# A change to a kernel

A Trainium2 kernel in Tile for eight cores. Each change is traced through the code before it is run; then its result is given, and at the end why.

## The inputs

From the reference program:

~~~python
D_MODEL = 1024
BATCH = 1
SEQ = 512
DEPTH = 1
GRID_W = 64
CTX_LEN = 256
HEAD_DIM = 64
ROPE_THETA = 10000.0
NORM_EPS = 1e-6
Q_BLOCK = 128
DIFF_HEADS = 4
DIFF_V_DIM = 2 * HEAD_DIM
DIFF_WIDTH = DIFF_HEADS * DIFF_V_DIM
GQA_Q_HEADS = 8
GQA_KV_HEADS = 2
GQA_GROUP = GQA_Q_HEADS // GQA_KV_HEADS
GQA_WIDTH = GQA_Q_HEADS * HEAD_DIM
MIX_WIDTH = DIFF_WIDTH + GQA_WIDTH
GQA_KV_WIDTH = GQA_KV_HEADS * HEAD_DIM
IN_COLS = 3 * DIFF_WIDTH + GQA_WIDTH + 2 * GQA_KV_WIDTH
_IN_SPLITS = (DIFF_WIDTH, 2 * DIFF_WIDTH, 3 * DIFF_WIDTH,
              3 * DIFF_WIDTH + GQA_WIDTH, 3 * DIFF_WIDTH + GQA_WIDTH + GQA_KV_WIDTH)
PEER_HEADS = 8
PEER_N_KEYS = 128
PEER_N_EXPERTS = PEER_N_KEYS * PEER_N_KEYS
PEER_QUERY_DIM = 256
PEER_HALF = PEER_QUERY_DIM // 2
PEER_TOPK = 16
PEER_CHUNK = 128
kernel_name = "hymba_diffattn_gqa_peer_dit"
_drawn_inputs = setup_float32
def setup_float32(seed: int = 0) -> dict:
    key = jax.random.key(0)
    ks = jax.random.split(key, 24)
    D = D_MODEL
    nrm = lambda k, shape, s: jax.random.normal(k, shape, jnp.float32) * s
    return {
        "x": nrm(ks[0], (BATCH, SEQ, D), 1.0),
        "c": nrm(ks[1], (BATCH, D), 1.0),
        "ctx": nrm(ks[2], (BATCH, CTX_LEN, D), 1.0),
        "c_ctx": nrm(ks[3], (D,), 1.0),
        "w_mod": nrm(ks[4], (DEPTH, D, 6 * D), 0.5 * D ** -0.5),
        "b_mod": nrm(ks[5], (DEPTH, 6 * D), 0.01),
        "norm1_g": 1.0 + nrm(ks[6], (DEPTH, D), 0.02),
        "norm2_g": 1.0 + nrm(ks[7], (DEPTH, D), 0.02),
        "w_in": nrm(ks[8], (DEPTH, D, IN_COLS), D ** -0.5),
        "w_out": nrm(ks[9], (DEPTH, MIX_WIDTH, D), MIX_WIDTH ** -0.5),
        "diff_lq1": nrm(ks[10], (DEPTH, HEAD_DIM), 0.1),
        "diff_lk1": nrm(ks[11], (DEPTH, HEAD_DIM), 0.1),
        "diff_lq2": nrm(ks[12], (DEPTH, HEAD_DIM), 0.1),
        "diff_lk2": nrm(ks[13], (DEPTH, HEAD_DIM), 0.1),
        "diff_subln_g": 1.0 + nrm(ks[14], (DEPTH, DIFF_V_DIM), 0.02),
        "gqa_q_norm_g": 1.0 + nrm(ks[15], (DEPTH, HEAD_DIM), 0.02),
        "gqa_k_norm_g": 1.0 + nrm(ks[16], (DEPTH, HEAD_DIM), 0.02),
        "peer_wq": nrm(ks[17], (DEPTH, D, PEER_HEADS * PEER_QUERY_DIM), D ** -0.5),
        "peer_subkeys": nrm(ks[18], (DEPTH, PEER_HEADS, 2, PEER_N_KEYS, PEER_HALF), PEER_HALF ** -0.5),
        "peer_u": nrm(ks[19], (DEPTH, PEER_N_EXPERTS, D), D ** -0.5),
        "peer_v": nrm(ks[20], (DEPTH, PEER_N_EXPERTS, D), (PEER_HEADS * PEER_TOPK) ** -0.5),
        "final_norm_g": 1.0 + nrm(ks[21], (D,), 0.02),
    }
def setup_float32(seed=0):
    import zlib
    import numpy as np
    out = dict(_drawn_inputs(seed))
    spreads = {}
    factors = {'b_mod': 5.908,
     'norm1_g': 8.0,
     'norm2_g': 8.0,
     'diff_lq1': 8.0,
     'diff_lq2': 4.989,
     'diff_subln_g': 8.0,
     'gqa_q_norm_g': 8.0,
     'gqa_k_norm_g': 8.0,
     'peer_wq': 3.715,
     'peer_subkeys': 3.704,
     'peer_u': 4.157,
     'peer_v': 3.704,
     'final_norm_g': 2.743}
    for name, (base, spread) in spreads.items():
        noise = np.random.default_rng([zlib.crc32(name.encode()), seed]).standard_normal(out[name].shape)
        drawn = base * np.exp(spread * noise) if base else spread * noise
        out[name] = __import__('jax').numpy.asarray(drawn.astype(out[name].dtype))
    for name, factor in factors.items():
        out[name] = (out[name] * factor).astype(out[name].dtype)
    return out
def setup_inputs():
    return {k: jnp.asarray(v).astype(jnp.bfloat16) for k, v in setup_float32(0).items()}
~~~

## The kernel

This version passes the check below.

~~~python
import contextlib
import math
import ml_dtypes
import numpy as np
import concourse.bass as bass
from concourse import mybir
BF = mybir.dt.bfloat16
F16 = mybir.dt.float16
F32 = mybir.dt.float32
U32 = mybir.dt.uint32
I32 = mybir.dt.int32
AF = mybir.ActivationFunctionType
OP = mybir.AluOpType
AX = mybir.AxisListType
EPS = 1e-6
LIMIT = 171008
KEEP = ("x1T", "h2", "gfr", "qT", "wq")
def input_shard_spec():
    eight = ("core_a", "core_b", "hbm")
    return {
        "peer_wq": (None, None, eight),
        "peer_subkeys": (None, eight, None, None, None),
        "peer_u": (None, eight, None),
        "peer_v": (None, eight, None),
    }
def _rope_tables():
    half = 16
    freqs = 10000.0 ** (-np.arange(half, dtype=np.float32) / half)
    n = np.arange(512)
    rows, cols = n // 64, n % 64
    cos = np.zeros((512, 64), np.float32)
    sin = np.zeros((512, 64), np.float32)
    for axis, pos in enumerate((rows, cols)):
        ang = pos.astype(np.float32)[:, None] * freqs[None, :].astype(np.float32)
        c, s = np.cos(ang), np.sin(ang)
        cos[:, axis * 32 : axis * 32 + 16] = c
        cos[:, axis * 32 + 16 : axis * 32 + 32] = c
        sin[:, axis * 32 : axis * 32 + 16] = -s
        sin[:, axis * 32 + 16 : axis * 32 + 32] = s
    tab = np.stack([cos, sin], 0).reshape(2, 4, 128, 64)
    tab = np.stack([tab * 0.125, tab], 0)
    return np.ascontiguousarray(tab.transpose(3, 0, 1, 2, 4)).reshape(128, 1024).astype(np.float32)
def kernel(tc, ins, outs):
    nc = tc.nc
    V, S, P, T, SY = nc.vector, nc.scalar, nc.gpsimd, nc.tensor, nc.sync
    out = outs[0]
    rope_d = nc.inline_tensor(_rope_tables(), name="rope_tab")
    blk = np.kron(np.eye(16, dtype=np.float32), np.ones((8, 8), np.float32))
    rsel = np.zeros((128, 8, 128), np.float32)
    for p in range(128):
        for g in range(8):
            rsel[p, g, (p % 16) * 8 + g] = 1.0
    iota = np.tile(np.arange(128, dtype=np.float32), (128, 1))
    iota16 = np.tile(np.repeat(np.arange(16, dtype=np.float32), 16), (128, 1))
    eye = np.eye(128, dtype=np.float32)
    cst = np.concatenate([eye, blk], axis=1)
    cst_d = nc.inline_tensor(np.ascontiguousarray(cst), name="cst_tab")
    bcst = np.concatenate([eye, iota16, rsel.reshape(128, 1024), iota], axis=1).astype(ml_dtypes.bfloat16)
    bcst_d = nc.inline_tensor(np.ascontiguousarray(bcst), name="bcst_tab")
    with contextlib.ExitStack() as st:
        cp = st.enter_context(tc.sbuf_pool(name="cp", bufs=1))
        fx = st.enter_context(tc.sbuf_pool(name="fx", bufs=1))
        wk = st.enter_context(tc.sbuf_pool(name="wk", bufs=2))
        ps = st.enter_context(tc.psum_pool(name="ps", bufs=1))
        def bank(shape, dt, name, tag="b"):
            return ps.tile(shape, dt, name=name, tag=tag, bufs=2)
        def bank2(name):
            return ps.tile([128, 1024], F32, name=name, tag="s2", bufs=2)
        held, freed = [], []
        def big(shape, dt, name):
            size = -(-int(np.prod(shape[1:])) * mybir.dt.size(dt) // 32) * 32
            if size <= 600 or name in KEEP:
                return fx.tile(shape, dt, name=name)
            spots = {0, LIMIT - size} | {b for _, b, _ in held} | {a - size for a, _, _ in held if a >= size}
            spots |= {e for pair in freed for e in pair}
            best = None
            for lo in spots:
                hi = lo + size
                if hi > LIMIT or any(a < hi and lo < b for a, b, _ in held):
                    continue
                age = max([n + 1 for n, (a, b) in enumerate(freed) if a < hi and lo < b], default=0)
                key = (age, lo if size > 2100 else -lo, lo)
                if best is None or key < best:
                    best = key
            assert best is not None, (name, size, sorted(held))
            lo = best[2]
            held.append((lo, lo + size, name))
            return cp.tile(shape, dt, name=name, offset=lo)
        def done(*names):
            for n in names:
                for h in [x for x in held if x[2] == n]:
                    held.remove(h)
                    freed.append(h[:2])
        mod1 = big([128, 8, 4], F32, "mod1")
        mod2 = big([128, 8, 4], F32, "mod2")
        oR = big([128, 768], F16, "oR")
        hT = [big([128, 8, 256], F16, f"hT{i}") for i in range(2)]
        cr = [big([128, 3, 16], BF, f"cr{q}") for q in range(4)]
        Gr = [big([128, 8, 256], BF, f"Gr{q}") for q in range(4)]
        pr = [[big([128, 512], BF, f"pr{q}{h}") for h in range(2)] for q in range(4)]
        yr = [big([128, 1024], BF, f"yr{q}") for q in range(4)]
        shared = [mod1[:], mod2[:], oR[:], hT[0][:], hT[1][:]] + [t[:] for t in cr + Gr + sum(pr, []) + yr]
        cc = st.enter_context(tc.collective(replica_groups=[list(range(8))], shared_outs=shared, sems=25))
        sem = list(cc.sems)
        def send(dst, src, i, **kw):
            inc = cc.remote_dma_broadcast_einops(dst, src, remote_sem=sem[i], **kw)
            cc.wait_inc(sem[i], inc, acquire=[dst])
        ms = tc.manual_schedule()
        ms.__enter__()
        S.preload_act_table_set("natural_log_exp_and_others")
        pid = SY.partition_id()
        rows = big([81, 128], BF, "rows")
        S.dma_start(out=rows[0:8, :], in_=ins["c"][0].rearrange("(k p) -> k p", p=128))
        S.dma_start(out=rows[8:16, :], in_=ins["c_ctx"][:].rearrange("(k p) -> k p", p=128))
        bcst_t = big([128, 1536], BF, "bcst_t")
        S.dma_start(out=bcst_t[:, 0:128], in_=bcst_d[:, 0:128])
        wm1 = big([128, 8, 256], BF, "wm1")
        SY.dma_start(out=wm1[:], in_=ins["w_mod"][0].rearrange("(k p) n -> p k n", p=128)[:, :, bass.ds(pid * 256, 256)])
        xn = [big([128, 2, 1024], BF, f"xn{i}") for i in range(3)]
        P.dma_start(out=rows[16:64, :], in_=ins["b_mod"][0].rearrange("(k p) -> k p", p=128))
        P.dma_start(out=rows[64:72, :], in_=ins["norm1_g"][0].rearrange("(k p) -> k p", p=128))
        SY.dma_start(out=xn[0][:], in_=ins["ctx"][0].rearrange("(q p) d -> p q d", p=128))
        x_src = ins["x"][0].rearrange("(q p) d -> p q d", p=128)
        SY.dma_start(out=xn[1][:, 0, :], in_=x_src[:, 0, :])
        idb = bcst_t[:, 0:128]
        iofx = bcst_t[:, 128:384].rearrange("p (a k) -> p a k", a=16)
        rselb = bcst_t[:, 384:1408].rearrange("p (g f) -> p g f", g=8)
        ones = big([128, 128], BF, "ones")
        P.memset(ones[:], 1.0)
        epst = big([128, 1], F32, "epst")
        P.memset(epst[:], EPS)
        QL = big([128, 4, 2, 128], F16, "QL")
        P.memset(QL[:], 0.0)
        def rsqrt_mean(dst, src, n):
            S.activation(dst, src, AF.Ln, scale=1.0 / n, bias=epst[: dst.shape[0], :])
            S.activation(dst, dst, AF.Exp, scale=-0.5)
        rp = bank([128, 16], BF, "rp")
        T.transpose(rp[:], rows[0:16, :], idb[0:16, 0:16])
        cols = big([128, 81], F32, "cols")
        sg = big([128, 16], F32, "sg")
        V.tensor_scalar_max(sg[:], rp[:], -80.0)
        S.activation(sg[:], sg[:], AF.Exp, scale=-1.0)
        V.tensor_scalar_add(sg[:], sg[:], 1.0)
        V.reciprocal(sg[:], sg[:])
        V.tensor_mul(sg[:], sg[:], rp[:])
        CV = big([128, 8, 2, 2], F16, "CV")
        sgv = sg[:].rearrange("p (w k) -> p k w", w=2)
        V.tensor_copy(CV[:, :, 0, :], sgv)
        V.tensor_sub(CV[:, :, 1, :], sgv, CV[:, :, 0, :])
        mps = bank([128, 2, 2, 2], F32, "mps")
        for j in range(2):
            for k in range(8):
                T.matmul(mps[:, j, :, :], lhsT=wm1[:, k, j * 128 : (j + 1) * 128], rhs=CV[:, k, :, :], start=(k == 0), stop=(k == 7))
        mine1 = big([128, 4], F32, "mine1")
        V.tensor_reduce(mine1[:].rearrange("p (j w) -> p j w", j=2), mps[:].rearrange("p j h w -> p j w h"), axis=AX.X, op=OP.add)
        send(mod1[:], mine1[:], 0, repeat="R p f -> S p R f")
        done("wm1")
        wi = big([128, 8, 448], BF, "wi")
        w_in = ins["w_in"][0].rearrange("(k p) n -> p k n", p=128)
        V.tensor_copy(wi[:, 0, 0:1], mine1[:, 0:1])
        rope = big([128, 2, 2, 4, 64], F32, "rope")
        rope_src = rope_d[:, :].rearrange("p (g a q d) -> p g a q d", g=2, a=2, q=4)
        gqk = big([128, 2, 64], BF, "gqk")
        for lo, n, off in ((0, 64, pid * 64 + 512), (64, 64, (pid // 4) * 64 + 2048), (128, 64, pid * 64), (192, 64, pid * 64 + 1536),
                           (256, 128, (pid // 2) * 128 + 1024), (384, 64, (pid // 4) * 64 + 2176)):
            SY.dma_start(out=wi[:, :, lo : lo + n], in_=w_in[:, :, bass.ds(off, n)])
            if lo == 192:
                SY.dma_start(out=rope[:, 1], in_=rope_src[:, 1])
                SY.dma_start(out=gqk[:, 0, :], in_=ins["gqa_q_norm_g"][0].partition_broadcast(128))
                SY.dma_start(out=gqk[:, 1, :], in_=ins["gqa_k_norm_g"][0].partition_broadcast(128))
            if lo == 64:
                SY.dma_start(out=xn[1][:, 1, :], in_=x_src[:, 1, :])
                SY.dma_start(out=xn[2][:], in_=x_src[:, 2:4, :])
        idh = big([128, 128], F16, "idh")
        V.tensor_copy(idh[:], idb)
        SY.dma_start(out=rope[:, 0], in_=rope_src[:, 0])
        wm2 = big([128, 8, 512], BF, "wm2")
        for i in range(2):
            SY.dma_start(out=wm2[:, 4 * i : 4 * i + 4, :],
                         in_=ins["w_mod"][0].rearrange("(k p) n -> p k n", p=128)[:, 4 * i : 4 * i + 4, bass.ds(pid * 512 + 2048, 512)])
        SY.dma_start(out=rows[72:80, :], in_=ins["norm2_g"][0].rearrange("(k p) -> k p", p=128))
        SY.dma_start(out=rows[80:81, :], in_=ins["diff_subln_g"][:, :])
        lamv = big([128, 4, 64], BF, "lamv")
        for i, n in enumerate(("diff_lq1", "diff_lk1", "diff_lq2", "diff_lk2")):
            SY.dma_start(out=lamv[:, i, :], in_=ins[n][0].partition_broadcast(128))
        xo = big([64, 1024], BF, "xo")
        xrr = ins["x"][0].rearrange("(q r t) d -> q r t d", q=4, r=8)
        for q in range(4):
            SY.dma_start(out=xo[q * 16 : (q + 1) * 16, :], in_=xrr[q, bass.ds(pid, 1), :, :].rearrange("r t d -> (r t) d"))
        skn = big([128, 2, 128], BF, "skn")
        SY.dma_start(out=skn[:], in_=ins["peer_subkeys"][0, 0].rearrange("a n d -> n a d"))
        fgr = big([8, 128], BF, "fgr")
        SY.dma_start(out=fgr[:], in_=ins["final_norm_g"][:].rearrange("(k p) -> k p", p=128))
        wo = big([128, 8, 1024], BF, "wo")
        for i in range(4):
            SY.dma_start(out=wo[:, 2 * i : 2 * i + 2, :], in_=ins["w_out"][0].rearrange("(k p) n -> p k n", p=128)[:, 2 * i : 2 * i + 2, :])
        wq = big([128, 8, 256], BF, "wq")
        SY.dma_start(out=wq[:], in_=ins["peer_wq"][0].rearrange("(k p) n -> p k n", p=128))
        cst_t = big([128, 256], F32, "cst_t")
        SY.dma_start(out=cst_t[:], in_=cst_d[:, :])
        SY.dma_start(out=bcst_t[:, 128:1536], in_=bcst_d[:, 128:1536])
        idf = cst_t[:, 0:128]
        blk8 = cst_t[:, 128:256]
        xT = big([128, 8, 768], BF, "xT")
        ss = big([128, 6], F32, "ss")
        rs = big([128, 6], F32, "rs")
        def sq(q):
            junk = wk.tile([128, 1024], BF, name="junk", bufs=1)
            S.activation(junk[:], xn[q // 2][:, q % 2, :], AF.Square, accum_out=ss[:, q : q + 1])
        def xtrans(q):
            xp = bank([128, 8, 128], BF, "xp", tag="u")
            for k in range(8):
                T.transpose(xp[:, k, :], xn[q // 2][:, q % 2, k * 128 : (k + 1) * 128], idb)
            return xp
        def xcopy(q, xp, copy):
            copy(xT[:, :, q * 128 : (q + 1) * 128], xp[:])
        def gram(dst, q):
            for k in range(8):
                xq = xT[:, k, q * 128 : (q + 1) * 128]
                T.matmul(dst, lhsT=xq, rhs=xq, start=(k == 0), stop=(k == 7))
        def diag(q, src):
            junkd = wk.tile([128, 128], BF, name="junkd", bufs=1)
            V.scalar_tensor_tensor(junkd[:], src, 1.0, idb, op0=OP.mult, op1=OP.mult, accum_out=ss[:, q : q + 1])
        def ln_mean(dst, src):
            S.activation(dst, src, AF.Ln, scale=1.0 / 1024, bias=epst[:])
        xcopy(0, xtrans(0), V.tensor_copy)
        sq(0)
        sq(1)
        xcopy(1, xtrans(1), S.copy)
        rp2 = bank([128, 72], BF, "rp2")
        T.transpose(rp2[:], rows[0:72, :], idb[0:72, 0:72])
        V.tensor_copy(cols[:, 16:72], rp2[:, 16:72])
        bm = cols[:, 16:64]
        n1 = cols[:, 64:72]
        xp2 = xtrans(2)
        M1 = mod1[:].rearrange("p r f -> p (r f)").rearrange("p (c w) -> p c w", w=2)
        A = big([128, 8, 2], F32, "A")
        AH = big([128, 8, 2], F32, "AH")
        AL = big([128, 8, 2], F32, "AL")
        B = big([128, 8, 2], F32, "B")
        SH = big([128, 8, 2, 2], F16, "SH")
        bc2 = lambda t: t.unsqueeze(2).to_broadcast([128, 8, 2])
        V.tensor_add(A[:], M1[:, 8:16, :], bc2(bm[:, 8:16]))
        V.tensor_add(B[:], M1[:, 0:8, :], bc2(bm[:, 0:8]))
        V.scalar_tensor_tensor(A[:], A[:], 1.0, bc2(n1), op0=OP.add, op1=OP.mult)
        V.tensor_copy(SH[:, :, :, 0], B[:])
        V.tensor_scalar_mul(AL[:], A[:], 2097153.0)
        V.tensor_sub(SH[:, :, :, 1], B[:], SH[:, :, :, 0])
        V.tensor_sub(AH[:], AL[:], A[:])
        V.tensor_sub(AH[:], AL[:], AH[:])
        V.tensor_sub(AL[:], A[:], AH[:])
        FH = [big([128, 8, 128], F16, f"FH{i}") for i in range(3)]
        FL = [big([128, 8, 128], F16, f"FL{i}") for i in range(3)]
        FV = [big([128, 8, 192], F16, f"FV{i}") for i in range(2)]
        def fold_hi(i, c0, w, ks):
            for k in ks:
                V.tensor_scalar_mul(FH[i][:, k, :], wi[:, k, c0 : c0 + 128], AH[:, k, w : w + 1])
        def fold_act(i, c0, w, ks):
            for k in ks:
                S.activation(FL[i][:, k, :], wi[:, k, c0 : c0 + 128], AF.Copy, scale=AL[:, k, w : w + 1])
        def fold(i, c0, w):
            fold_hi(i, c0, w, range(8))
            for k in range(0, 8, 2):
                V.tensor_scalar_mul(FL[i][:, k, :], wi[:, k, c0 : c0 + 128], AL[:, k, w : w + 1])
            fold_act(i, c0, w, range(1, 8, 2))
        shp = bank([128, 4, 2, 2], F32, "shp")
        shs = big([128, 4, 2], F32, "shs")
        shx = big([128, 2, 4, 2], F16, "shx")
        shb_k = big([128, 2, 128], F32, "shb_k")
        shb_v = big([128, 512], F32, "shb_v")
        COL = (0, 128, 256, 320)
        def shift(b0, b1):
            for b in range(b0, b1):
                for k in range(8):
                    T.matmul(shp[:, b, :, :], lhsT=wi[:, k, COL[b] : COL[b] + 128], rhs=SH[:, k, :, :], start=(k == 0), stop=(k == 7))
        def shift_evac(b0, b1):
            V.tensor_reduce(shs[:, b0:b1, :], shp[:, b0:b1, :, :], axis=AX.X, op=OP.add)
            V.tensor_copy(shx[:, 0, b0:b1, :], shs[:, b0:b1, :])
            V.tensor_sub(shx[:, 1, b0:b1, :], shs[:, b0:b1, :], shx[:, 0, b0:b1, :])
        def spread(dst, parts):
            for w, b, o in parts:
                i0 = 64 if b == 3 else 0
                for a in range(2):
                    T.matmul(dst[:, o : o + 128 - i0], lhsT=shx[:, a, b, w : w + 1].to_broadcast([128, 128]), rhs=idh[:, i0:128], start=(a == 0), stop=(a == 1))
        fold(1, 0, 1)
        xcopy(2, xp2, S.copy)
        del xp2
        def keep_warm(n, rhs, lhsT):
            warm = bank([128, 512], F32, "warm", tag="s2")
            for _ in range(n):
                T.matmul(warm[:], lhsT=lhsT, rhs=rhs, start=True, stop=True)
        keep_warm(2, xn[0][:, 0, 0:512], idb)
        shift(0, 1)
        xp3 = xtrans(3)
        xcopy(3, xp3, V.tensor_copy)
        del xp3
        fold(0, 0, 0)
        CT = big([128, 2, 4, 2, 64], F32, "CT")
        ST = big([128, 2, 4, 2, 64], F32, "ST")
        gkf = big([128, 2, 2, 64], F32, "gkf")
        P.tensor_copy(gkf[:, 0, :, :], gqk[:])
        gv = gqk[:].rearrange("p g (a h i) -> p g a h i", a=2, h=2)
        gs = gkf[:, 1, :, :].rearrange("p g (a h i) -> p g a h i", a=2, h=2)
        for g in range(2):
            P.tensor_copy(gs[:, g, :, 0, :], gv[:, g, :, 1, :])
            P.tensor_copy(gs[:, g, :, 1, :], gv[:, g, :, 0, :])
        for g in (1, 0):
            P.tensor_copy(CT[:, g, :, 0, :], rope[:, g, 0, :, :])
            P.tensor_copy(ST[:, g, :, 0, :], rope[:, g, 1, :, :])
            P.tensor_mul(CT[:, g, :, 1, :], rope[:, g, 0, :, :], gkf[:, 0, g : g + 1, :].to_broadcast([128, 4, 64]))
            P.tensor_mul(ST[:, g, :, 1, :], rope[:, g, 1, :, :], gkf[:, 1, g : g + 1, :].to_broadcast([128, 4, 64]))
        def fold_v(w, k0, k1):
            P.tensor_mul(FV[w][:, k0:k1, :], wi[:, k0:k1, 256:448], A[:, k0:k1, w].unsqueeze(2).to_broadcast([128, k1 - k0, 192]))
        done("xn0", "xn1", "xn2", "rope")
        Y = big([128, 2, 4, 2, 64], F32, "Y")
        Yc = big([128, 2, 2, 64], F32, "Yc")
        VV = big([128, 6, 192], F16, "VV")
        ssg = big([128, 10], F32, "ssg")
        rsg = big([128, 10], F32, "rsg")
        Z = big([128, 2, 4, 2, 64], F32, "Z")
        t2 = big([128, 2, 4, 2, 64], F32, "t2")
        sqc = big([128, 2, 64], F32, "sqc")
        QH = big([128, 4, 2, 2, 64], F16, "QH")
        KN = big([128, 6, 2, 2, 64], F16, "KN")
        KT = [big([128, 768], F16, f"KT{hd}") for hd in range(2)]
        QHT = [big([128, 2, 512], F16, f"QT{hd}") for hd in range(2)]
        PK, PQ, PV = [None] * 2, [None] * 2, [None] * 3
        def project(dst, q, parts):
            for n_, W_ in enumerate(parts):
                for k in range(8):
                    T.matmul(dst, lhsT=xT[:, k, q * 128 : (q + 1) * 128], rhs=W_[:, k, :],
                             start=(n_ == 0 and k == 0), stop=(n_ == len(parts) - 1 and k == 7))
        fh = lambda t: t.rearrange("p h d -> p (h d)")
        def split_k(sl, Zk, E=V):
            S.copy(KN[:, sl, :, 0, :], Zk)
            E.tensor_sub(KN[:, sl, :, 1, :], Zk, KN[:, sl, :, 0, :])
        def trans_k(lo, n, copy):
            kp = bank([128, 2, n * 128], F16, "kp", tag="u")
            for hd in range(2):
                for j in range(n):
                    T.transpose(kp[:, hd, j * 128 : (j + 1) * 128], KN[:, lo + j, hd, :, :].rearrange("p a d -> p (a d)"), idh[:])
            for hd in range(2):
                (copy or (S.copy if hd else V.tensor_copy))(KT[hd][:, lo * 128 : (lo + n) * 128], kp[:, hd, :])
        def split_q_hi(sl):
            zf = Z[:, 0, sl, :, :].rearrange("p q h d -> p (q h) d")
            qh = QH[:, sl, :, :, :].rearrange("p q h a d -> p (q h) a d")
            for a in range(2):
                S.copy(qh[:, :, a, :], zf)
        def split_q_lo(sl):
            V.tensor_sub(QL[:, sl, :, 0:64], Z[:, 0, sl, :, :], QH[:, sl, :, 0, :])
        def trans_q(a):
            qps = []
            for hd in range(2):
                qp = bank([128, 2, 256], F16, "qp", tag="u")
                for j in range(2):
                    T.transpose(qp[:, 0, j * 128 : (j + 1) * 128], QH[:, 2 * a + j, hd, :, :].rearrange("p a d -> p (a d)"), idh[:])
                    T.transpose(qp[:, 1, j * 128 : (j + 1) * 128], QL[:, 2 * a + j, hd, :], idh[:])
                qps.append(qp)
            return qps
        def evac_q(a, qps):
            for hd in range(2):
                (S.copy if hd else V.tensor_copy)(QHT[hd][:, :, a * 256 : (a + 1) * 256], qps[hd][:])
        def rope_views(g, j):
            sl = slice(2 * j, 2 * j + 2)
            f = lambda t: t[:, g, sl, :, :].rearrange("p q h d -> p (q h d)")
            hv = lambda t: f(t).rearrange("p (a h i) -> p a h i", h=2, i=16)
            return sl, f, hv
        sqxs = {}
        def rope_t2(g, j):
            sl, f, hv = rope_views(g, j)
            sqx = sqxs[g, j] = wk.tile([128, 2, 64], F32, name="sqx", bufs=2)
            S.activation(sqx[:], Y[:, g, sl, 1, :], AF.Square)
            V.tensor_mul(hv(t2)[:, :, 0, :], hv(Y)[:, :, 1, :], hv(ST)[:, :, 0, :])
            V.tensor_mul(hv(t2)[:, :, 1, :], hv(Y)[:, :, 0, :], hv(ST)[:, :, 1, :])
        def rope_red(g, j, o):
            V.tensor_reduce(ssg[:, o : o + 2], sqxs[g, j][:], axis=AX.X, op=OP.add)
        def rope_swap(g, j, o):
            rope_t2(g, j)
            rope_red(g, j, o)
        def rope_mul(g, j, E=V):
            sl, f, hv = rope_views(g, j)
            E.tensor_mul(f(Z), f(Y), f(CT))
        def rope_add(g, j, E=V):
            sl, f, hv = rope_views(g, j)
            E.tensor_add(f(Z), f(Z), f(t2))
        def rope_sum(g, j):
            rope_mul(g, j)
            rope_add(g, j)
        def rope_norm(g, j, o, E=V):
            Zg = Z[:, g, 2 * j : 2 * j + 2, 1, :]
            E.tensor_mul(Zg, Zg, rsg[:, o : o + 2].unsqueeze(2).to_broadcast([128, 2, 64]))
        def rs_norm(o, n):
            rsqrt_mean(rsg[:, o : o + n], ssg[:, o : o + n], 64)
        def evac(g, j):
            src, off = (PK[j], shb_k[:, 0, :]) if g else (PQ[j], shb_v[:, 0:128])
            (PK if g else PQ)[j] = None
            for i in range(2):
                q = 2 * j + i
                V.scalar_tensor_tensor(fh(Y[:, g, q, :, :]), src[:, i * 128 : (i + 1) * 128], rs[:, 2 + q : 3 + q], off, op0=OP.mult, op1=OP.add)
        def project_v(t):
            if PV[t // 2] is None:
                PV[t // 2] = bank([128, 384], F32, "pv")
            project(PV[t // 2][:, (t % 2) * 192 : (t % 2 + 1) * 192], t, (FV[1 if t < 2 else 0],))
        def evac_v(t):
            o = 320 if t < 2 else 128
            V.scalar_tensor_tensor(VV[:, t, :], PV[t // 2][:, (t % 2) * 192 : (t % 2 + 1) * 192], rs[:, t : t + 1],
                                   shb_v[:, o : o + 192], op0=OP.mult, op1=OP.add)
            if t % 2:
                PV[t // 2] = None
        def mod2_part(mps2, j):
            for k in range(8):
                T.matmul(mps2[:, j, :], lhsT=wm2[:, k, j * 128 : (j + 1) * 128], rhs=CV[:, k, :, 0], start=(k == 0), stop=(k == 7))
        shift_evac(0, 1)
        PKc = bank([128, 768], F32, "pkc", tag="s2")
        for q in range(2):
            project(PKc[:, q * 128 : (q + 1) * 128], q, (FH[1], FL[1]))
        PK[0] = bank([128, 256], F32, "pk0", tag="s2")
        sq(4)
        for q in (2, 3):
            gram(PKc[:, q * 128 + 256 : q * 128 + 384], q)
        for q in (2, 3):
            diag(q, PKc[:, q * 128 + 256 : q * 128 + 384])
        project(PK[0][:, 0:128], 2, (FH[0], FL[0]))
        sk = bank([128, 256], F32, "sk")
        spread(sk, ((0, 0, 0), (1, 0, 128)))
        rsqrt_mean(rs[:, 0:4], ss[:, 0:4], 1024)
        S.copy(shb_k[:].rearrange("p w n -> p (w n)"), sk[:])
        project(PK[0][:, 128:256], 3, (FH[0], FL[0]))
        xp4 = xtrans(4)
        xp5 = xtrans(5)
        sq(5)
        for q in range(2):
            V.scalar_tensor_tensor(fh(Yc[:, q, :, :]), PKc[:, q * 128 : (q + 1) * 128], rs[:, q : q + 1], shb_k[:, 1, :], op0=OP.mult, op1=OP.add)
        xcopy(4, xp4, S.copy)
        evac(1, 0)
        del PKc
        S.activation(sqc[:], Yc[:, :, 1, :], AF.Square)
        rope_t2(1, 0)
        xcopy(5, xp5, V.tensor_copy)
        del xp4, xp5
        shift(1, 4)
        shift_evac(1, 4)
        rope_red(1, 0, 4)
        V.tensor_reduce(ssg[:, 6:8], sqc[:], axis=AX.X, op=OP.add)
        fold_act(2, 128, 0, range(0, 2))
        fold_hi(2, 128, 0, range(0, 8))
        rs_norm(4, 4)
        rsqrt_mean(rs[:, 4:6], ss[:, 4:6], 1024)
        fold_act(2, 128, 0, range(2, 8))
        PK[1] = bank([128, 256], F32, "pk1", tag="u")
        for q in (2, 3):
            project(PK[1][:, (q - 2) * 128 : (q - 1) * 128], 2 + q, (FH[0], FL[0]))
        sv = bank([128, 512], F32, "sv")
        spread(sv, ((0, 1, 0), (0, 2, 128), (0, 3, 256), (1, 2, 320), (1, 3, 448)))
        evac(1, 1)
        rope_mul(1, 0, P)
        rope_add(1, 0, P)
        rope_norm(1, 0, 4, P)
        P.tensor_mul(Yc[:, :, 1, :], Yc[:, :, 1, :], rsg[:, 6:8].unsqueeze(2).to_broadcast([128, 2, 64]))
        P.tensor_mul(Yc[:, :, 1, :], Yc[:, :, 1, :], gkf[:, 0, 1:2, :].to_broadcast([128, 2, 64]))
        rope_t2(1, 1)
        split_k(slice(2, 4), Z[:, 1, 0:2, :, :], P)
        rope_mul(1, 1)
        rope_add(1, 1)
        rope_red(1, 1, 8)
        S.copy(shb_v[:], sv[:])
        rs_norm(8, 2)
        split_k(slice(0, 2), Yc[:], P)
        del sv, sk
        for k in range(0, 8, 2):
            fold_v(0, k, k + 2)
        PQ[0] = bank([128, 256], F32, "pq0", tag="u")
        for q in range(2):
            project(PQ[0][:, q * 128 : (q + 1) * 128], 2 + q, (FH[2], FL[2]))
        PQ[1] = bank([128, 256], F32, "pq1", tag="s2")
        for q in range(2):
            project(PQ[1][:, q * 128 : (q + 1) * 128], 4 + q, (FH[2], FL[2]))
        evac(0, 0)
        rope_norm(1, 1, 8)
        rope_t2(0, 0)
        rope_red(0, 0, 0)
        rope_mul(0, 0)
        rope_add(0, 0)
        S.copy(KN[:, 4:6, :, 0, :], Z[:, 1, 2:4, :, :])
        rs_norm(0, 2)
        rope_norm(0, 0, 0)
        split_q_hi(slice(0, 2))
        V.tensor_sub(KN[:, 4:6, :, 1, :], Z[:, 1, 2:4, :, :], KN[:, 4:6, :, 0, :])
        split_q_lo(slice(0, 2))
        trans_k(0, 4, None)
        keep_warm(2, xT[:, 0, 0:512], idb)
        trans_k(4, 2, V.tensor_copy)
        for k in range(0, 8, 2):
            fold_v(1, k, k + 2)
        qps = trans_q(0)
        evac_q(0, qps)
        evac(0, 1)
        lam_init = 0.8 - 0.6 * math.exp(0.0)
        pre = bank([128, 896], BF, "pre")
        T.transpose(pre[:, 0:81], rows[0:81, :], idb[0:81, 0:81])
        xop = pre[:, 96:608].rearrange("p (k t) -> p k t", k=8)
        for k in range(8):
            T.transpose(xop[:, k, :], xo[:, k * 128 : (k + 1) * 128], idb[0:64, 0:64])
        for a in range(2):
            T.transpose(pre[:, 608 + a * 128 : 736 + a * 128], skn[:, a, :], idb)
        T.transpose(pre[:, 864:872], fgr[:], idb[0:8, 0:8])
        rope_t2(0, 1)
        rope_red(0, 1, 2)
        rs_norm(2, 2)
        rope_mul(0, 1)
        V.tensor_copy(cols[:, 72:81], pre[:, 72:81])
        fgc = big([128, 8], F32, "fgc")
        V.tensor_copy(fgc[:], pre[:, 864:872])
        n2 = cols[:, 72:80]
        subg = big([128, 1], F32, "subg")
        V.tensor_scalar_mul(subg[:], cols[:, 80:81], 1.0 - lam_init)
        xoT = big([128, 8, 64], BF, "xoT")
        S.copy(xoT[:].rearrange("p k t -> p (k t)"), pre[:, 96:608])
        skT = big([128, 2, 128], BF, "skT")
        S.copy(skT[:].rearrange("p a n -> p (a n)"), pre[:, 608:864])
        del pre, xop
        done("FH0", "FH1", "FH2", "FL0", "FL1", "FL2")
        osb = big([128, 4, 192], F16, "osb")
        pts = [big([128, 768], F16, f"pt{i}") for i in range(4)]
        pTs = [big([128, 768], F16, f"pT{i}") for i in range(3)]
        st_ = {}
        sps, pps = {}, {}
        def score(u):
            hd, q = u % 2, u // 2
            sp = sps[u] = bank2("sp")
            for a in range(2):
                lq = QHT[hd][:, a, q * 128 : (q + 1) * 128]
                T.matmul(sp[:, 0:512], lhsT=lq, rhs=KT[hd][:, 0:512], start=(a == 0), stop=(a == 1))
                T.matmul(sp[:, 512:768], lhsT=lq, rhs=KT[hd][:, 512:768], start=(a == 0), stop=(a == 1))
        def soft(u):
            sp = sps.pop(u)
            nm = wk.tile([128, 1], F32, name="nm", bufs=4)
            V.tensor_reduce(nm[:], sp[:, 0:768], axis=AX.X, op=OP.max, negate=True)
            sm = wk.tile([128, 1], F32, name="sm", bufs=6)
            S.activation(pts[u % 4][:], sp[:, 0:768], AF.Exp, bias=nm[:], accum_out=sm[:])
            st_[u] = sm
        def ptrans(u):
            pp = pps[u] = bank([128, 768], F16, "pp", tag="u")
            for kt in range(6):
                T.transpose(pp[:, kt * 128 : (kt + 1) * 128], pts[u % 4][:, kt * 128 : (kt + 1) * 128], idh[:])
        def pcopy(u):
            (S.copy if u == 2 else V.tensor_copy)(pTs[u % 3][:], pps.pop(u)[:])
            V.reciprocal(st_[u][:], st_[u][:])
        def values(u):
            hd, q = u % 2, u // 2
            c0, c1 = (0, 128) if hd == 0 else (128, 192)
            op_ = bank([128, 128], F32, "op_")
            for kt in range(6):
                T.matmul(op_[:, 0 : c1 - c0], lhsT=pTs[u % 3][:, kt * 128 : (kt + 1) * 128], rhs=VV[:, kt, c0:c1], start=(kt == 0), stop=(kt == 5))
            S.activation(osb[:, q, c0:c1], op_[:, 0 : c1 - c0], AF.Copy, scale=st_[u][:])
        lpr = big([128, 2, 64], F32, "lpr")
        ls = big([128, 2], F32, "ls")
        nlam = big([128, 1], F32, "nlam")
        pick = big([128, 2, 64], BF, "pick")
        pick32 = big([128, 64], F32, "pick32")
        def lam(step):
            if step == 0:
                lv = lamv[:].rearrange("p (a b) d -> p a b d", b=2)
                V.tensor_mul(lpr[:], lv[:, :, 0, :], lv[:, :, 1, :])
            elif step == 1:
                V.tensor_reduce(ls[:], lpr[:], axis=AX.X, op=OP.add)
                S.activation(ls[:], ls[:], AF.Exp)
            elif step == 2:
                V.scalar_tensor_tensor(nlam[:], ls[:, 1:2], -lam_init, ls[:, 0:1], op0=OP.add, op1=OP.subtract)
            elif step == 3:
                idw = idb.rearrange("p (r s t) -> p r s t", r=4, s=2)
                V.scalar_tensor_tensor(pick32[:].rearrange("p (r t) -> p r t", r=4), idw[:, :, 1, :], nlam[:], idw[:, :, 0, :], op0=OP.mult, op1=OP.add)
            elif step == 4:
                V.tensor_copy(pick[:, 0, :], pick32[:])
            else:
                V.tensor_sub(pick[:, 1, :], pick32[:], pick[:, 0, :])
        score(0)
        score(1)
        soft(0)
        project_v(4)
        project_v(5)
        project_v(0)
        soft(1)
        rope_add(0, 1)
        rope_norm(0, 1, 2)
        split_q_hi(slice(2, 4))
        evac_v(4)
        evac_v(5)
        split_q_lo(slice(2, 4))
        score(2)
        ptrans(0)
        soft(2)
        pcopy(0)
        project_v(1)
        score(3)
        ptrans(1)
        pcopy(1)
        soft(3)
        project_v(2)
        qps = trans_q(1)
        evac_q(1, qps)
        del qps
        project_v(3)
        for t in range(4):
            evac_v(t)
        done("xT", "wi", "FV0", "FV1")
        for u in range(4, 8):
            score(u)
            soft(u)
            values(u - 4)
            ptrans(u - 2)
            pcopy(u - 2)
            lam(u - 4)
        values(4)
        ptrans(6)
        pcopy(6)
        lam(4)
        ptrans(7)
        values(5)
        pcopy(7)
        lam(5)
        values(6)
        values(7)
        mps2 = bank([128, 4, 2], F32, "mps2", tag="s2")
        for j in range(4):
            mod2_part(mps2, j)
        mine2 = big([128, 4], F32, "mine2")
        send(oR[:], osb[:].rearrange("p q d -> p (q d)"), 2, rearrange="R (S p) f -> S (R p) f")
        V.tensor_reduce(mine2[:], mps2[:], axis=AX.X, op=OP.add)
        send(mod2[:], mine2[:], 1, repeat="R p f -> S p R f")
        del mps2
        done("KN", "QH", "QL", "KT0", "KT1", "QT0", "QT1", "VV", "pt0", "pt1", "pt2", "pt3", "pT0", "pT1", "pT2")
        done("CT", "ST", "Y", "Yc", "Z", "t2", "sqc", "gkf", "shb_k", "shb_v", "wm2")
        u_src = ins["peer_u"][0].rearrange("(i p) d -> p i d", p=128)
        uT, uns = [], []
        def u_load(c, after=None):
            uT.append(big([128, 8, 256], BF, f"uT{c}"))
            uns.append(big([128, 2, 1024], BF, f"un{c}"))
            if after is not None:
                P.tensor_copy(uns[c][:, 0, 0:1], after)
            SY.dma_start(out=uns[c][:], in_=u_src[:, c * 2 : c * 2 + 2, :])
        ups = {}
        def u_mm(i, tag="u"):
            up = ups[i] = bank([128, 8, 128], BF, "up", tag=tag)
            for k in range(8):
                T.transpose(up[:, k, :], uns[i // 2][:, i % 2, k * 128 : (k + 1) * 128], idb)
        def u_copy(i, eng):
            eng(uT[i // 2][:, :, (i % 2) * 128 : (i % 2 + 1) * 128], ups.pop(i)[:])
            if i % 2 == 1:
                done(f"un{i // 2}")
        def u_trans(i, eng, tag="u"):
            u_mm(i, tag)
            u_copy(i, eng)
        for c in range(4):
            u_load(c)
        u_trans(0, V.tensor_copy)
        u_trans(1, V.tensor_copy)
        oRv = oR[:].rearrange("p (q d) -> p q d", q=4)
        dp = bank([128, 4, 64], F32, "dp", tag="s2")
        gp = bank([128, 4, 64], F32, "gp")
        idv = idh[:].rearrange("p (r s t) -> p r s t", r=4, s=2)
        for q in range(4):
            for i in range(2):
                T.matmul(dp[:, q, :], lhsT=oRv[:, q, 0:128], rhs=pick[:, i, :], start=(i == 0), stop=(i == 1))
        for s in range(2):
            for q in range(4):
                T.matmul(gp[s * 64 : (s + 1) * 64, q, :], lhsT=oRv[:, q, 128:192], rhs=idv[:, :, s, :], start=True, stop=True)
        OT = big([128, 2, 4, 4, 16], F16, "OT")
        odf = dp[:].rearrange("p q f -> p (q f)")
        sqd = big([128, 256], BF, "sqd")
        S.activation(sqd[:], odf, AF.Square)
        V.tensor_copy(OT[:, 1, :, :, :], gp[:].rearrange("p q (r t) -> p q r t", r=4))
        del gp
        u_mm(2)
        dsp = bank([128, 256], F32, "dsp")
        T.matmul(dsp[:], lhsT=ones[:], rhs=sqd[:], start=True, stop=True)
        for c in range(4, 8):
            u_load(c, sqd[:, 0:1])
        iox = big([128, 128, 16], BF, "iox")
        P.tensor_copy(iox[:], bcst_t[:, 1408:1536].unsqueeze(2).to_broadcast([128, 128, 16]))
        ebase = big([128, 16], F32, "ebase")
        P.memset(ebase[:], math.e)
        xps_ = bank([128, 8, 64], F32, "xps_")
        def out_proj(part):
            for dt in range(8):
                for h in range(4):
                    T.matmul(xps_[:, dt, :], lhsT=wo[:, part * 4 + h, dt * 128 : (dt + 1) * 128], rhs=OT[:, part, :, h, :],
                             start=(part == 1 and dt == 0 and h == 0), stop=(part == 0 and dt == 7 and h == 3))
        out_proj(1)
        rsd = big([128, 256], F32, "rsd")
        rsqrt_mean(rsd[:], dsp[:], 128)
        u_copy(2, S.copy)
        u_mm(3)
        V.scalar_tensor_tensor(OT[:, 0, :, :, :].rearrange("p q h t -> p (q h t)"), odf, subg[:],
                               rsd[:], op0=OP.mult, op1=OP.mult)
        out_proj(0)
        u_copy(3, V.tensor_copy)
        del dp, odf
        for i in range(4, 6):
            u_mm(i)
        m2 = big([128, 32], F32, "m2")
        V.tensor_add(m2[:], mod2[:].rearrange("p r f -> p (r f)"), bm[:, 16:48])
        g1, B2, g2 = m2[:, 0:8], m2[:, 8:16], m2[:, 24:32]
        reps = [big([128, 16, 8], F32, f"rep{a}") for a in range(2)]
        for a, src in enumerate((g2, fgc[:])):
            P.tensor_copy(reps[a][:], src.unsqueeze(1).to_broadcast([128, 16, 8]))
        A2 = big([128, 8], F32, "A2")
        V.scalar_tensor_tensor(A2[:], m2[:, 16:24], 1.0, n2, op0=OP.add, op1=OP.mult)
        x1T = big([128, 8, 64], F32, "x1T")
        sq1 = big([128, 8, 64], BF, "sq1")
        xa = big([128, 8, 64], F32, "xa")
        xst = big([128, 4, 16, 8], F32, "xst")
        halves = [slice(0, 4), slice(4, 8)]
        for hs in halves:
            V.tensor_mul(x1T[:, hs, :], xps_[:, hs, :], g1[:, hs].unsqueeze(2).to_broadcast([128, 4, 64]))
        for hs in halves:
            V.tensor_add(x1T[:, hs, :], x1T[:, hs, :], xoT[:, hs, :])
            S.activation(sq1[:, hs, :], x1T[:, hs, :], AF.Square)
        P.tensor_copy(xst[:], x1T[:].rearrange("p g (q t) -> p q t g", q=4))
        V.tensor_mul(xa[:], x1T[:], A2[:].unsqueeze(2).to_broadcast([128, 8, 64]))
        s1p = bank([128, 64], F32, "s1p")
        for k in range(8):
            T.matmul(s1p[:], lhsT=ones[:], rhs=sq1[:, k, :], start=(k == 0), stop=(k == 7))
        for i in range(6, 8):
            u_mm(i, "s2")
        rs2 = big([128, 64], F32, "rs2")
        rsqrt_mean(rs2[:], s1p[:], 1024)
        h2 = big([128, 8, 64], F16, "h2")
        for i, hs in enumerate(halves):
            V.tensor_mul(xa[:, hs, :], xa[:, hs, :], rs2[:].unsqueeze(1).to_broadcast([128, 4, 64]))
            V.tensor_add(h2[:, hs, :], xa[:, hs, :], B2[:, hs].unsqueeze(2).to_broadcast([128, 4, 64]))
            send(hT[i][:], h2[:, hs, :].rearrange("p k t -> p (k t)"), (3, 24)[i], repeat="R p f -> S p R f")
        done("wo", "osb", "xoT", "OT", "sqd", "rsd", "sq1", "xa", "xo")
        act = big([128, 4, 16, 128], BF, "act")
        xpg = bank([128, 4, 128], F32, "xpg")
        for q in range(4):
            T.transpose(xpg[:, q, :], xst[:, q, :, :].rearrange("p t g -> p (t g)"), idf)
        gfp = bank([128, 2, 128], F32, "gfp")
        for a in range(2):
            T.transpose(gfp[:, a, :], reps[a][:].rearrange("p t g -> p (t g)"), idf)
        u_copy(4, S.copy)
        u_mm(8)
        x1g = big([128, 4, 128], F32, "x1g")
        S.copy(x1g[:], xpg[:])
        u_copy(6, S.copy)
        u_mm(10, "s2")
        gfr = big([128, 2, 128], F32, "gfr")
        S.copy(gfr[:], gfp[:])
        u_copy(5, V.tensor_copy)
        u_mm(9)
        u_copy(8, S.copy)
        u_copy(7, V.tensor_copy)
        u_mm(11, "s2")
        u_copy(10, S.copy)
        u_copy(9, V.tensor_copy)
        u_copy(11, V.tensor_copy)
        del xpg, gfp
        def hk(k):
            return hT[k // 4][:, :, k % 4 * 64 : (k % 4 + 1) * 64]
        qT = big([128, 2, 4, 8, 16], F16, "qT")
        qps_ = [bank([128, 8, 4, 16], F32, "qp_") for _ in range(2)]
        def queries(half):
            for a in range(2):
                for k in range(4 * half, 4 * half + 4):
                    T.matmul(qps_[a][:], lhsT=wq[:, k, a * 128 : (a + 1) * 128], rhs=hk(k), start=(k == 0), stop=(k == 7))
        queries(0)
        queries(1)
        for a in range(2):
            qp_ = qps_[a]
            (S.copy if a else V.tensor_copy)(qT[:, a, :, :, :].rearrange("p q r t -> p r q t"), qp_[:])
        del qp_, qps_
        scs, parts = {}, {}
        def route_scores(q):
            sc = bank([128, 2, 128], F32, "sc")
            for a in range(2):
                T.matmul(sc[:, a, :], lhsT=qT[:, a, q, :, :].rearrange("p r t -> p (r t)"), rhs=skT[:, a, :], start=True, stop=True)
            scs[q] = sc
        def route_top(q):
            sc = scs[q]
            v16 = wk.tile([128, 2, 16], F32, name="v16")
            ix = wk.tile([128, 2, 16], U32, name="ix")
            w1 = wk.tile([128, 2, 128], F32, name="w1", bufs=1)
            both = range(2)
            for a in both:
                V.max(v16[:, a, 0:8], sc[:, a, :])
            for a in both:
                V.match_replace(w1[:, a, :], in_to_replace=v16[:, a, 0:8], in_values=sc[:, a, :], imm_value=-3e38)
            for a in both:
                V.max_index(ix[:, a, 0:8], v16[:, a, 0:8], sc[:, a, :])
            for a in both:
                V.max(v16[:, a, 8:16], w1[:, a, :])
            for a in both:
                V.max_index(ix[:, a, 8:16], v16[:, a, 8:16], w1[:, a, :])
            ixf = wk.tile([128, 2, 16], BF, name="ixf")
            V.tensor_copy(ixf[:], ix[:])
            cand = wk.tile([128, 16, 16], F32, name="cand")
            V.tensor_tensor(cand[:], v16[:, 0, :].unsqueeze(2).to_broadcast([128, 16, 16]),
                            v16[:, 1, :].unsqueeze(1).to_broadcast([128, 16, 16]), op=OP.add)
            cf = cand[:].rearrange("p a b -> p (a b)")
            best = wk.tile([128, 16], F32, name="best")
            pos = wk.tile([128, 16], U32, name="pos")
            w2 = wk.tile([128, 256], F32, name="w2")
            V.max(best[:, 0:8], cf)
            V.max_index(pos[:, 0:8], best[:, 0:8], cf)
            V.match_replace(w2[:], in_to_replace=best[:, 0:8], in_values=cf, imm_value=-3e38)
            V.max(best[:, 8:16], w2[:])
            V.max_index(pos[:, 8:16], best[:, 8:16], w2[:])
            ex = wk.tile([128, 16], F32, name="ex")
            zs = wk.tile([128, 1], F32, name="zs")
            V.tensor_scalar(ex[:], best[:], best[:, 0:1], None, op0=OP.subtract)
            P.tensor_tensor(ex[:], ebase[:], ex[:], op=OP.pow)
            ab = wk.tile([128, 2, 16], U32, name="ab")
            V.tensor_scalar(ab[:, 0, :], pos[:], 4, None, op0=OP.logical_shift_right)
            V.tensor_scalar(ab[:, 1, :], pos[:], 15, None, op0=OP.bitwise_and)
            abf = wk.tile([128, 2, 16], BF, name="abf")
            V.tensor_copy(abf[:], ab[:])
            ct = wk.tile([128, 3, 16], BF, name="ct")
            eq = wk.tile([128, 2, 16, 16], BF, name="eq")
            V.tensor_tensor(eq[:], abf[:].unsqueeze(2).to_broadcast([128, 2, 16, 16]),
                            iofx.unsqueeze(1).to_broadcast([128, 2, 16, 16]), op=OP.is_equal)
            V.tensor_mul(eq[:], eq[:], ixf[:].unsqueeze(3).to_broadcast([128, 2, 16, 16]))
            with nc.allow_low_precision("key indices below 128 are exact in bf16"):
                V.tensor_reduce(ct[:, 0:2, :], eq[:].rearrange("p c a k -> p c k a"), axis=AX.X, op=OP.add)
            parts[q] = ct, ex, zs
        def route_gate(q):
            ct, ex, zs = parts[q]
            V.tensor_reduce(zs[:], ex[:], axis=AX.X, op=OP.add)
            V.reciprocal(zs[:], zs[:])
            V.tensor_scalar_mul(ct[:, 2, :], ex[:], zs[:])
        def route_send(q):
            ct = parts[q][0]
            tp = bank([16, 3, 128], BF, "tp")
            for a in range(3):
                T.transpose(tp[:, a, :], ct[:, a, :], idb)
            cto = wk.tile([16, 3, 128], BF, name="cto", bufs=4)
            V.tensor_copy(cto[:], tp[:])
            send(cr[q][:], cto[:], 4 + q, rearrange="R k c (S t) -> S (R k) c t")
        hot = {}
        def one_hot(q):
            At = big([128, 128, 16], BF, f"At{q}")
            Bt = big([128, 128, 16], BF, f"Bt{q}")
            bc = lambda c: cr[q][:, c, :].unsqueeze(1).to_broadcast([128, 128, 16])
            V.tensor_tensor(Bt[:], iox[:], bc(1), op=OP.is_equal)
            V.tensor_tensor(At[:], iox[:], bc(0), op=OP.is_equal)
            hot[q] = At, Bt, big([128, 8, 16, 16], BF, f"Gs{q}")
        def one_hot_gate(q):
            At = hot[q][0]
            V.tensor_tensor(At[:], At[:], cr[q][:, 2, :].unsqueeze(1).to_broadcast([128, 128, 16]), op=OP.mult)
        def gates(q, part, n):
            At, Bt, Gs = hot[q]
            for g in range(part * n, part * n + n, n):
                gps = bank2("gps")[:].rearrange("p (t f) -> p t f", t=8) if n == 8 else bank([128, 4, 128], F32, "gps4", tag="u")[:]
                for t in range(n):
                    T.matmul(gps[:, t, :], lhsT=Bt[:, :, g + t], rhs=At[:, :, g + t], start=True, stop=True)
                S.copy(Gs[:, :, :, g : g + n].rearrange("p s i t -> p t (s i)"), gps)
            if part == 16 // n - 1:
                send(Gr[q][:], Gs[:].rearrange("p s i t -> p s (i t)"), 8 + q, rearrange="R p S f -> S p R f")
                done(f"At{q}", f"Bt{q}", f"Gs{q}")
        vt = []
        v_src = ins["peer_v"][0].rearrange("(i p) d -> p i d", p=128)
        def expert_in(i):
            ap_ = bank([128, 8, 4, 16], F32, "ap_", tag="u")
            for k in range(8):
                T.matmul(ap_[:], lhsT=uT[i // 2][:, k, (i % 2) * 128 : (i % 2 + 1) * 128], rhs=hk(k), start=(k == 0), stop=(k == 7))
            S.activation(act[:, :, i, :].rearrange("p q (r t) -> p r q t", t=16), ap_[:], AF.Gelu)
            if i % 2 == 0:
                t = big([128, 2, 1024], BF, f"vt{i // 2}")
                S.copy(t[:, 0, 0:1], act[:, 0, i, 0:1])
                SY.dma_start(out=t[:], in_=v_src[:, i : i + 2, :])
                vt.append(t)
            else:
                done(f"uT{i // 2}")
        Ws = {}
        def weigh(q, lo, hi):
            if lo == 0:
                Ws[q] = big([128, 16, 128], BF, f"W{q}")
            V.tensor_mul(Ws[q][:, lo:hi, :].rearrange("p i (r t) -> p i r t", t=16),
                         act[:, q, lo:hi, :].rearrange("p i (r t) -> p i r t", t=16),
                         Gr[q][:].rearrange("p r (i t) -> p i r t", t=16)[:, lo:hi])
        u_trans(12, S.copy, "s2")
        route_scores(0)
        route_scores(1)
        route_top(0)
        route_gate(0)
        for i in range(16):
            if 0 < i < 4:
                u_trans(12 + i, S.copy, "s2")
            expert_in(i)
            if i == 3:
                route_send(0)
                route_top(1)
                one_hot(0)
                route_gate(1)
                one_hot_gate(0)
            if i == 7:
                route_scores(2)
                route_send(1)
                route_top(2)
                one_hot(1)
                route_gate(2)
                one_hot_gate(1)
            if i in (8, 9):
                gates(0, i - 8, 8)
            if i == 11:
                route_scores(3)
                weigh(0, 0, 8)
            if i in (13, 14):
                gates(1, i - 13, 8)
            if i == 12:
                route_send(2)
                route_top(3)
        S.preload_act_table_set("natural_log_exp_and_others")
        weigh(0, 8, 16)
        route_gate(3)
        one_hot(2)
        ysum = {}
        def finish_sum(q):
            rp_ = bank([128, 128], F32, "rp_")
            for g in range(8):
                T.matmul(rp_[:], lhsT=rselb[:, g, :], rhs=pr[q][g // 4][:, g % 4 * 128 : (g % 4 + 1) * 128], start=(g == 0), stop=(g == 7))
            y = wk.tile([128, 128], F32, name="y")
            V.tensor_mul(y[:], rp_[:], gfr[:, 0, :])
            V.tensor_add(y[:], y[:], x1g[:, q, :])
            ysq = wk.tile([128, 128], F32, name="ysq")
            ys = wk.tile([128, 1], F32, name="ys")
            S.activation(ysq[:], y[:], AF.Square, accum_out=ys[:])
            ysum[q] = y, ys
        def finish_norm(q):
            y, ys = ysum[q]
            yp = bank([128, 1], F32, "yp")
            T.matmul(yp[:], lhsT=blk8, rhs=ys[:], start=True, stop=True)
            yr_s = wk.tile([128, 1], F32, name="yr_s")
            rsqrt_mean(yr_s[:], yp[:], 1024)
            yo = wk.tile([128, 128], BF, name="yo")
            V.scalar_tensor_tensor(yo[:], y[:], yr_s[:], gfr[:, 1, :], op0=OP.mult, op1=OP.mult)
            send(yr[q][:], yo[:], 20 + q, repeat="R (p g) f -> S (R p) (g f)", sizes={"g": 8})
            SY.dma_start(out=out[0, q * 128 : (q + 1) * 128, :], in_=yr[q][:])
        for q in range(4):
            for h in range(2):
                n = 2 * q + h
                vp = bank([128, 512], F32, "vp", tag="s2")
                pb = wk.tile([128, 512], BF, name="pb", bufs=4)
                for i in range(16):
                    if n == 0 and i == 8:
                        one_hot_gate(2)
                        route_send(3)
                        weigh(1, 0, 16)
                        one_hot(3)
                        one_hot_gate(3)
                    if i % 4 == 0 and 16 < 16 * n + i <= 48:
                        part = (16 * n + i - 20) // 4
                        gates(2 + part // 4, part % 4, 4)
                    if i == 8 and q and h:
                        finish_norm(q - 1)
                    T.matmul(vp[:], lhsT=Ws[q][:, i, :], rhs=vt[i // 2][:, i % 2, h * 512 : (h + 1) * 512], start=(i == 0), stop=(i == 15))
                S.copy(pb[:], vp[:])
                send(pr[q][h][:], pb[:], 12 + n, rearrange="R (S p) f -> S (R p) f")
                if h == 0 and q:
                    finish_sum(q - 1)
                    if q < 3:
                        weigh(q + 1, 0, 16)
        finish_sum(3)
        finish_norm(3)
        ms.__exit__(None, None, None)
~~~

## The check

Each version is built for the chip and then run in the instruction-level simulator with its race detector on. The run must end, and the outputs must be finite and agree with the reference within bounds. A version can fail by a data race, a semaphore race, a deadlock, NaN or inf, wrong values, a read of memory that it has not written, or a refusal by the build. The simulator fills memory that was never written with NaN and refuses most reads of bytes that still belong to an earlier tile. Tile gives a tile its slot at its first write; tiles of one tag take their slots in the order in which the code first writes them, while other ready work may be reordered; a deadlock over slots is found when the kernel is built.

## Change 1, to the kernel above

~~~diff
--- before.py
+++ after.py
@@ -349,17 +349,16 @@
         def split_q_lo(sl):
             V.tensor_sub(QL[:, sl, :, 0:64], Z[:, 0, sl, :, :], QH[:, sl, :, 0, :])
         def trans_q(a):
-            qps = []
+            qps = bank([128, 2, 2, 256], F16, "qp", tag="u" if a else "b")
             for hd in range(2):
-                qp = bank([128, 2, 256], F16, "qp", tag="u")
+                qp = qps[:, hd, :, :]
                 for j in range(2):
                     T.transpose(qp[:, 0, j * 128 : (j + 1) * 128], QH[:, 2 * a + j, hd, :, :].rearrange("p a d -> p (a d)"), idh[:])
                     T.transpose(qp[:, 1, j * 128 : (j + 1) * 128], QL[:, 2 * a + j, hd, :], idh[:])
-                qps.append(qp)
             return qps
         def evac_q(a, qps):
             for hd in range(2):
-                (S.copy if hd else V.tensor_copy)(QHT[hd][:, :, a * 256 : (a + 1) * 256], qps[hd][:])
+                (S.copy if hd else V.tensor_copy)(QHT[hd][:, :, a * 256 : (a + 1) * 256], qps[:, hd, :, :])
         def rope_views(g, j):
             sl = slice(2 * j, 2 * j + 2)
             f = lambda t: t[:, g, sl, :, :].rearrange("p q h d -> p (q h d)")
@@ -494,6 +493,7 @@
             fold_v(1, k, k + 2)
         qps = trans_q(0)
         evac_q(0, qps)
+        del qps
         evac(0, 1)
         lam_init = 0.8 - 0.6 * math.exp(0.0)
         pre = bank([128, 896], BF, "pre")
~~~

### Trace

1. The hunks, in order.
   - `trans_q` makes one tile `[128, 2, 2, 256]` F16 in place of two `[128, 2, 256]` tiles. Its tag is "b" for `a=0` and "u" for `a=1`. The transposes write it through `qp = qps[:, hd, :, :]`.
   - `evac_q` reads `qps[:, hd, :, :]` in place of `qps[hd][:]`.
   - `del qps` is added after the first `evac_q(0, qps)`.

   No SBUF tile, semaphore or collective is touched.

2. Does the merged tile fit one bank? 2·2·256 elements of 2 bytes are 2048 bytes, exactly one 2 KiB bank. Tags "b" and "u" keep two one-bank slots each and "s2" two slots of two banks, so the total stays at 2+2+4 = 8 banks.

3. Shapes and views. For `hd=0`, `j=0`, the high part goes to `qps[:, 0, 0, 0:128]` and the low part to `qps[:, 0, 1, 0:128]`. For `hd=1`, `j=1`, they go to `qps[:, 1, 0, 128:256]` and `qps[:, 1, 1, 128:256]`. The eight blocks of 128 columns cover all 1024 elements once, so no unwritten element is read. The evacuation source is `[128, 2, 256]`, equal to `QHT[hd][:, :, a*256:(a+1)*256]`. Input, identity and output are all F16. Each block has even length, unit step and a start that is a multiple of 256 bytes, so paired 2-byte words land at their own addresses.

4. Do eight transposes into one bank disturb each other through the written bits? The Trainium skill's PSUM page says a 2-byte transpose never accumulates: it clears the bits of the bank and overwrites, leaving unwritten data alone. No accumulation group shares this tile, so clearing bits loses nothing.

5. Can VectorE and ScalarE now collide? `(S.copy if hd else V.tensor_copy)` formerly read two banks and now reads the two halves of one. The PSUM page counts even read against read on one bank and quadrant as a collision, so an order is required. Both reads belong to one tile, and Tile's bank-overlap tracking serializes a same-bank pair from two engines within one tensor. VectorE reading `hd=0` while TensorE still writes `hd=1` falls under the same tracking. `trans_k(0, 4, None)` has the same form: `kp` is 2·512·2 = 2048 bytes and is split between VectorE and ScalarE. The cost is a serial wait, with no unordered access.

6. Slots of tag "b" around `a=0`. The order of first writes is `rp`, `mps`, `rp2`, `shp`, `sk`, `sv`, `qp`, `pre`, PV[2], PV[0], PV[1], `op_`.
   - `qp` takes the slot of `shp`, whose last reader, in `shift_evac(1, 4)`, is far earlier.
   - `pre` needs that of `sv`, read by `S.copy(shb_v[:], sv[:])` earlier.
   - PV[2], written by `project_v(4)`, needs `qp` evacuated; `evac_q(0, qps)` comes before it.
   - PV[0] needs the reads of `pre`; the copies to `cols`, `fgc`, `xoT` and `skT` all precede `project_v(0)`.
   - PV[1] needs `evac_v(4)` and `evac_v(5)`, issued before `project_v(2)`.
   - The first `op_` needs PV[0], read by `evac_v(0)` and `evac_v(1)` before `values(0)`.

   Every wait points to earlier code, so no cycle forms.

7. Slots of tag "u". The order becomes `pk1`, `pq0`, `kp`, `kp`, `pp` 0, `pp` 1, `qp`, `pp` 2, `pp` 3. `pp` 0 and 1 wait for the two `kp` evacuations. `qp` waits for `pcopy(0)`. `pp` 2 waits for `pcopy(1)`, and `pp` 3 for `evac_q(1, qps)`. All of these stand before their waiters. From there the sequence is as before.

8. Could later tiles be upset by the changed parity? With two equal slots a tile needs one of its predecessors freed, whichever index that is. `xps_`, `s1p` and the pair `qps_` meet the same predecessors in the same order.

9. Names. After `del qps` the name is next bound by `qps = trans_q(1)`, and the later `del qps` removes that one. Nothing between them reads `qps`; `qps_` is another name. `evac_q(0, qps)` has already emitted its reads, so the deletion cannot drop one.

10. Weighing. The riskiest new access is the pair of evacuations by two engines from one bank, closed by same-bank ordering inside the single tile `qps`. Slot waits run backwards only, and the values moved are unchanged. The forecast is a pass.

Verdict before the run: it passes the check (chance of passing: 95 in 100).

### Result

The version passed the check.

## Why change 1 passed

A near version deadlocked:

~~~text
concourse.bass_interp.DeadlockException: Deadlock detected!
Tile un1_1133 (needed by I-1134, InstDMACopy from kernel.py::640) is waiting for a slot of tag 'offset=79872 bytes=4096 bufs=1 align_bytes=32' of pool 'cp' (bufs=1); live tiles on the bytes of that tag's free slots: xT_239.
Tile qp_906 (needed by I-907, InstMatmult from kernel.py::356) is waiting for a slot of tag 'b' of pool 'ps' (bufs=2); all of that tag's slots are held by pv_833, pv_897.
If the tiles on a line above must be live at the same time, raise bufs= for their tag or give some of them another tag.
[cut]
~~~

From that version to this one:

~~~diff
--- before.py
+++ after.py
@@ -350,5 +350,5 @@
             V.tensor_sub(QL[:, sl, :, 0:64], Z[:, 0, sl, :, :], QH[:, sl, :, 0, :])
         def trans_q(a):
-            qps = bank([128, 2, 2, 256], F16, "qp")
+            qps = bank([128, 2, 2, 256], F16, "qp", tag="u" if a else "b")
             for hd in range(2):
                 qp = qps[:, hd, :, :]
@@ -494,4 +494,5 @@
         qps = trans_q(0)
         evac_q(0, qps)
+        del qps
         evac(0, 1)
         lam_init = 0.8 - 0.6 * math.exp(0.0)
~~~

The change could most easily have broken at `trans_q(1)`. By then `project_v(0)` has opened PV[0] and `project_v(2)` has opened PV[1], both tag "b" with `bufs=2`. They are emptied only by `for t in range(4): evac_v(t)`, after `evac_q(1, qps)`. `tag="u" if a else "b"` puts the second `qp` in "u". There it follows `pp` 0 and 1 and needs only `pcopy(0)`, issued earlier. The first `qp` takes "b" before any `pv` is open.

The near version used "b" both times. Its message says `qp_906` waits for tag 'b', "held by pv_833, pv_897". The first `qp` comes before any `pv`, and `evac_v(4)` and `evac_v(5)` have emptied PV[2] before `trans_q(1)`, so this is the second `qp` and the holders are PV[0] and PV[1]. The transposes wait on evacuations that the code puts behind them. `evac_v(0)` and `evac_v(1)` need no `qp`, and the slot rule alone does not keep them behind it; the deadlock shows that they did not move ahead, likely because the kernel is traced under `tc.manual_schedule()`. The `un1_1133` line is likely a consequence: `xT_239` is still live because `project_v(3)` reads it after `trans_q(1)`.

That message lists no earlier `qp` as a holder, so the slot of the first one was free without `del qps`. This version with the tag change but no `del` was not run. The deciding rule is the slot rule of the check, together with the code's order.

The trace in hindsight. The forecast was right. Steps 6 and 7 decided it. Recounted, the "b" order runs `sk`, `sv`, `qp`, `pre`, PV[2], PV[0], PV[1], `op_`, and the "u" order `kp`, `kp`, `pp` 0, `pp` 1, `qp`, `pp` 2, `pp` 3; each wait points to earlier code. The 2048 bytes, the eight blocks and the eight banks also recount. Step 7 reached the "u" placement without noting that "b" would have had both slots held by PV[0] and PV[1] there. Step 5 rests on Tile's same-bank ordering; the pass agrees with it in the simulator and leaves the chip open. Step 9 rests partly on the builder's handling of `del`.

To carry over. When PSUM tiles are merged or retagged, list for each use of the helper which tiles hold the tag's slots at that point, and check that at least one holder's last reader stands earlier in the code than the new tile's first write.
